# A change to a kernel

A Trainium2 kernel in Tile. Each change is traced through the code before it is run; then its result is given, and at the end why.

## The inputs

From the reference program:

~~~python
D_MODEL = 1024
BATCH = 1
SEQ = 256
DEPTH = 2
CTX_LEN = 256
GRID_W = 64
HEAD_DIM = 64
BRANCH_W = D_MODEL // 2
ATT_HEADS = BRANCH_W // HEAD_DIM
ATT_KV_HEADS = 2
ATT_GROUP = ATT_HEADS // ATT_KV_HEADS
WINDOW = 128
BLOCK = 128
ROPE_BASE = 10000.0
NEG_INF = -1e30
RWKV_HEADS = BRANCH_W // HEAD_DIM
RWKV_W = RWKV_HEADS * HEAD_DIM
W_LORA = 64
A_LORA = 64
G_LORA = 128
DECAY_SCALE = 0.606531
GN_EPS = 64e-5
S5_W = BRANCH_W
S5_GROUP_CH = 16
S5_GROUPS = S5_W // S5_GROUP_CH
S5_STATE = 64
D_FF = 2816
FFN_RES = 0.5
N_BRANCH = 3
N_MOD = 9
ALPHA = (2.0 * DEPTH) ** 0.25
BETA = (8.0 * DEPTH) ** -0.25
LN_EPS = 1e-6
ATT_Q = ATT_HEADS * HEAD_DIM
ATT_KV = ATT_KV_HEADS * HEAD_DIM
ATT_IN = ATT_Q + 2 * ATT_KV
RWKV_IN = 3 * RWKV_W + 2 * W_LORA + A_LORA + G_LORA
N_IN = ATT_IN + RWKV_IN + S5_W + N_BRANCH * D_MODEL
F32 = jnp.float32
kernel_name = 'hybrid_dit_gqa_rwkv7_s5_block'
~~~

The reference program's inputs, by name, type and shape:

~~~text
x: float32 [1, 256, 1024]
c: float32 [1, 1024]
ctx: float32 [1, 256, 1024]
c_ctx: float32 [1024]
w_ada: float32 [2, 1024, 9216]
b_ada: float32 [2, 9216]
ln_g: float32 [2, 3, 1024]
ln_b: float32 [2, 3, 1024]
ffn_w_in: float32 [2, 2, 1024, 5632]
ffn_w_out: float32 [2, 2, 2816, 1024]
w_in: float32 [2, 1024, 6208]
attn_sink: float32 [2, 8]
rwkv_mu: float32 [2, 1856]
rwkv_w0: float32 [2, 2, 512]
rwkv_w2: float32 [2, 2, 64, 512]
rwkv_a0: float32 [2, 512]
rwkv_a2: float32 [2, 64, 512]
rwkv_g2: float32 [2, 128, 512]
rwkv_k_k: float32 [2, 512]
rwkv_k_a: float32 [2, 512]
rwkv_r_k: float32 [2, 8, 64]
rwkv_gn_g: float32 [2, 512]
rwkv_gn_b: float32 [2, 512]
s5_a_re: float32 [2, 2, 32, 64]
s5_a_im: float32 [2, 2, 32, 64]
s5_log_step: float32 [2, 2, 32]
s5_b_re: float32 [2, 32, 64, 16]
s5_b_im: float32 [2, 32, 64, 16]
s5_c_re: float32 [2, 32, 16, 64]
s5_c_im: float32 [2, 32, 16, 64]
s5_d: float32 [2, 512]
s5_glu_w: float32 [2, 512, 512]
s5_glu_b: float32 [2, 512]
branch_proj: float32 [2, 3, 512, 1024]
w_out: float32 [2, 1024, 1024]
~~~

## The kernel

This version passes the check below. Parts that the changes do not touch are left out, as marked.

~~~python
import math
from contextlib import ExitStack, nullcontext
import numpy as np
import concourse.bass as bass
import concourse.tile as tile
from concourse import mybir
from concourse._compat import with_exitstack
F32 = mybir.dt.float32
F32R = mybir.dt.float32r
AF = mybir.ActivationFunctionType
ALU = mybir.AluOpType
PSUM = bass.MemoryType.PSUM
DRAM = bass.MemoryType.DRAM
D = 1024
SEQ = 256
DEPTH = 2
DFF = 2816
NF = DFF // 128
ALPHA = (2.0 * DEPTH) ** 0.25
FFN_RES = 0.5
# ... lines 21 to 32 stand in the diff
        self.uid = 0
# ... lines 34 to 45 stand in the diff
    def wide(self):
        return self.ps.tile([P, 2, 512], F32, name=self.n("pw"), tag="pw", bufs=self.nwide)
    def q(self, tag, bufs):
        return self.qp.tile([P, 512], F32, name=self.n(tag), tag=tag, bufs=bufs)
    def s(self, tag, bufs, dtype=F32):
        pool = self.ep if tag in EARLY else self.sp
        return pool.tile([P, 512], dtype, name=self.n(tag), tag=tag, bufs=bufs)
    def late(self, base, tag="late", bufs=12):
        return self.sp.tile([P, 512], F32, name=self.n(base), tag=tag, bufs=bufs)
    def load_x(self, src, after=None):
        nc, xt = self.nc, []
# ... lines 57 to 64 left out
    def n(self, base):
        self.uid += 1
        return f"{base}_{self.uid}"
    def slot(self, dtype=F32, base="s"):
        return self.sp.tile([P, 512], dtype, name=self.n(base), tag="s")
    def big(self, n, base):
        return self.sp.tile([P, n], F32, name=self.n(base), tag=base, bufs=1)
    def acc(self):
# ... lines 73 to 92 stand in the diff
        nc = self.nc
        with self.tc.issue_after(self.mm) if first and self.mm is not None else nullcontext():
            nc.tensor.matmul(ps, wh, xh, start=first, stop=False)
        nc.tensor.matmul(ps, wh, xl, start=False, stop=False)
# ... lines 97 to 99 left out
    def sum(self, ps, ws, xs):
        for i, (w, x) in enumerate(zip(ws, xs)):
            self.mm3(ps, *w, *x, i == 0, i == len(ws) - 1)
    def rsqrt(self, out, var, eps):
        nc = self.nc
        shape = list(out.shape)
# ... lines 106 to 110 left out
def ada(k, w_ada_l, b_ada_l, cond, groups, dst, rows_dram):
    nc = k.nc
    for chunks in groups:
# ... lines 114 to 135 stand in the diff
        pt = k.tmp()
        for i in range(4):
            nc.tensor.transpose(pt[:, i * P:i * P + m], rows[:m, i * P:(i + 1) * P], k.ident[:m, :m])
        for ci, ch in enumerate(chunks):
# ... lines 140 to 144 left out
    st = k.tp.tile([P, 2, 6], F32, name=k.n("bs"), tag="bs", bufs=4)
# ... lines 146 to 155 left out
class Modulate:
    def __init__(self, k, mods, shift, scale):
        self.k, self.mods, self.shift = k, mods, shift
# ... lines 159 to 161 left out
    def stream(self, s, xt):
        k, nc = self.k, self.k.nc
        nrm = []
        for t in xt:
            ag, r = ln_stats(k, t)
            nb = k.tp.tile([P, 1], F32, name=k.n("nb"), tag="nb", bufs=4)
            nc.vector.scalar_tensor_tensor(nb, ag[:, 0:1], -1.0, r, ALU.mult, ALU.mult)
            nt = [k.slot(base="nrm") for _ in range(2)]
# ... lines 170 to 175 stand in the diff
            for j in range(2):
# ... lines 177 to 185 stand in the diff
    for h in halves:
        t = k.late(base, *(("gate", 2) if base == "gate" else ()))
        k.nc.scalar.dma_start(t, src_row[h * 512:(h + 1) * 512].rearrange("(o n) -> o n", o=1).broadcast_to([P, 512]))
        out.append(t)
    return out
class Residual:
    def __init__(self, k, xt, gates, g_row, b_row, res):
        self.k, self.xt, self.res = k, xt, res
        self.gates = {(s, h): bcast_rows(k, gates[s], "gate", (h,))[0] for h in range(2) for s in range(len(gates))}
        self.g = bcast_rows(k, g_row, "g_bc")
        self.b = bcast_rows(k, b_row, "b_bc")
        self.st = {}
    def half(self, i, h, ps):
        k, nc = self.k, self.k.nc
        t = k.slot(base="rt")
        nc.vector.scalar_tensor_tensor(t, ps, self.res, self.gates[i // 2, h], ALU.mult, ALU.mult)
        x = self.xt[i][h]
        nc.vector.scalar_tensor_tensor(x, x, ALPHA, t, ALU.mult, ALU.add)
        if i not in self.st:
            self.st[i] = k.tp.tile([P, 2, 6], F32, name=k.n("rbs"), tag="rbs", bufs=6)
        nc.vector.bn_stats(self.st[i][:, h, :], x)
    def finish(self, i):
        k, nc = self.k, self.k.nc
        ag, r = ln_aggr(k, self.st[i])
        for h in range(2):
# ... lines 211 to 275 stand in the diff
C = 64
NCH = 8
PF = dict(mu=0, w0=15, a0=23, kk=27, ka=31, rk=35, gg=39, gb=43, d=47, gl=51)
NPF = 55
def load_pf(k, l, a):
    nc = k.nc
    rows = k.tp.tile([NPF, P], F32, name=k.n("pfr"), tag="pfr", bufs=1)
# ... lines 283 to 291 left out
    pt = k.tmp()
    nc.tensor.transpose(pt[:, :NPF], rows, k.ident[:NPF, :NPF])
    pf = k.tp.tile([P, NPF + 19], F32, name=k.n("pf"), tag="pf", bufs=2)
    nc.vector.tensor_copy(pf[:, :NPF], pt[:, :NPF])
    nc.vector.tensor_scalar(pf[:, NPF:NPF + 15], pf[:, 0:15], 0.5, None, ALU.mult)
# ... lines 297 to 302 stand in the diff
    ws = k.columns(w, c)
    ps = k.acc()
    for kk in range(8):
        k.mm3(ps[:, :tok], *ws[kk], uh[kk][:, :tok], ul[kk][:, :tok], kk == 0, kk == 7)
# ... lines 307 to 320 stand in the diff
    return o
# ... lines 322 to 339 stand in the diff
        return self.pf[:, c:c + 1]
    def prep(self, p, res):
        k, nc, pf, tok, ns = self.k, self.k.nc, self.pf, self.tok, self.ns
        cs = slice(p * P, (p + 1) * P)
# ... lines 344 to 357 stand in the diff
        sq = k.s("tm", 2)
        nc.scalar.activation(sq, kk, AF.Square)
        ss = k.tmp()
        nc.tensor.matmul(ss, k.ones_bd, sq, start=True, stop=True)
        nc.scalar.activation(sq, ss, AF.Sqrt, bias=k.eps12)
# ... lines 363 to 367 left out
        nc.scalar.activation(av, pa, AF.Sigmoid, bias=self.col("a0", p))
# ... lines 369 to 379 left out
        AR, BK = [], []
        pc = k.tp.tile([P, 2, NCH], F32, name=k.n("pc"), tag="pc", bufs=2)
        ch = lambda ap: ap.rearrange("p (n c) -> p n c", c=C)
# ... lines 383 to 422 left out
    def front(self, pr):
        k, nc = self.k, self.k.nc
        AR, BK = pr["AR"], pr["BK"]
        G = [[k.sp.tile([P, 8, 128], F32, name=k.n("G"), tag="G", bufs=8) for _ in range(2)] for _ in range(2)]
        Gv = lambda u, h: G[u // 8][h][:, u % 8]
        for st in range(2):
# ... lines 429 to 441 left out
        for st in range(2):
# ... lines 443 to 468 left out
        pr.update(G=Gv, X0=X0)
        for _ in range(4):
            yield 2
    def back(self, pr):
        k, nc = self.k, self.k.nc
        BK, Gv, X0 = pr["BK"], pr["G"], pr["X0"]
        BT, Z = [], []
        for st in range(2):
# ... lines 477 to 516 left out
        mb = lambda m: m[:, None, :].broadcast_to([P, 8, C])
# ... lines 518 to 552 left out
    def chain(self, pr):
        k, nc = self.k, self.k.nc
        AR, G = pr["AR"], pr["G"]
        o = pr["o"] = k.s("o", 1)
        S = None
        for st in range(2):
            out = st == 1 or self.ctx_out
            for n in range(4):
                Z = pr["Z"][2 * st + n // 2].rearrange("p (n d h c) -> p n d h c", n=2, d=2, h=2)[:, n % 2]
                BT = lambda d, h: pr["BT"][st][h][:, (2 * n + d) * C:(2 * n + d) * C + C]
                u0 = 8 * st + 2 * n
                py = k.tmp()
                for d in range(2):
# ... lines 566 to 575 stand in the diff
                pu = k.tmp()
# ... lines 577 to 598 left out
                    Sn = k.sp.tile([P, 128], F32, name=k.n("S"), tag="S", bufs=2)
# ... lines 600 to 627 left out
    def finish(self, pr):
        k, nc, p, n = self.k, self.k.nc, pr["p"], self.tok
        o = pr["o"]
        pm = k.tmp()
        nc.tensor.matmul(pm[:, :n], k.ones_bd, o[:, :n], start=True, stop=True)
        dv = k.s("tm", 2)
        nc.vector.scalar_tensor_tensor(dv[:, :n], pm[:, :n], -1.0 / 64, o[:, :n], ALU.mult, ALU.add)
        nc.scalar.activation(o[:, :n], dv[:, :n], AF.Square)
        pv = k.tmp()
        nc.tensor.matmul(pv[:, :n], k.ones_bd, o[:, :n], start=True, stop=True)
        nc.scalar.activation(o[:, :n], pv[:, :n], AF.Sqrt, bias=k.epsgn, scale=1.0 / 64)
        nc.vector.reciprocal(o[:, :n], o[:, :n])
        nc.vector.tensor_tensor(dv[:, :n], dv[:, :n], o[:, :n], ALU.mult)
        nc.vector.tensor_scalar(dv[:, :n], dv[:, :n], self.col("gg", p), self.col("gb", p), ALU.mult, ALU.add)
        nc.gpsimd.tensor_tensor(dv[:, :n], dv[:, :n], pr["bonus"][:, :n], ALU.add)
        lg = k.sp.tile([P, P], F32, name=k.n("lg"), tag="lg", bufs=1)
        nc.sync.dma_start(lg, self.a["rwkv_g2"][self.l][:, p * P:(p + 1) * P])
        pg = k.tmp()
        nc.tensor.matmul(pg[:, :n], lg, self.glo[:, :n], start=True, stop=True)
        nc.vector.tensor_tensor(dv[:, :n], dv[:, :n], pg[:, :n], ALU.mult)
# ... lines 648 to 654 stand in the diff
            yield from both(self.back(pr[p]), self.prep(p + 1, pr[p + 1]))
            yield from both(self.chain(pr[p]), self.front(pr[p + 1]))
            self.finish(pr[p])
            yield
        yield from both(self.back(pr[2]), self.prep(3, pr[3]))
    def last(self):
        pr = self.pr
        yield from both(self.chain(pr[2]), self.front(pr[3]))
        self.finish(pr[2])
        yield from self.back(pr[3])
# ... lines 665 to 670 stand in the diff
        yield c
    yield from b
def split_slot(k, v, n=512):
    nc = k.nc
    hi, lo = k.uslot(), k.uslot()
# ... lines 676 to 722 left out
    V = k.nc.vector
# ... lines 724 to 735 left out
def s5_tables(k, l, a, res):
    nc = k.nc
    tab = k.dp.tile([P, 32, 5, 128], F32, name=k.n("s5tab"), tag=f"s5tab{l}")
    slot = k.late
    half = lambda base: k.late(base)[:, :256]
    nat = slot("s5n")
    n6 = nat.rearrange("p (x c) -> p x c", c=64)
    are, aim, mag, th, t1, t2, lr, li = (n6[:64, i] for i in range(8))
    nat2 = slot("s5m")
    m6 = nat2.rearrange("p (x c) -> p x c", c=64)
    sn, cs, cr, ci, den = (m6[:64, i] for i in range(5))
# ... lines 747 to 750 left out
    V, G = nc.vector, nc.gpsimd
# ... lines 752 to 785 left out
    pt = k.tmp()
# ... lines 787 to 792 left out
    sc = slot("s5s")
# ... lines 794 to 798 left out
    lo = 1
# ... lines 800 to 810 left out
    for x, src in enumerate((pr, pi)):
# ... lines 812 to 819 left out
    Br, Bi, br, bi, t = (slot("s5b") for _ in range(5))
    v3 = lambda x: x.rearrange("p (g c) -> p g c", c=16)
    for x, src in ((Br, "s5_b_re"), (Bi, "s5_b_im")):
# ... lines 823 to 826 left out
    CT = []
    for src in ("s5_c_re", "s5_c_im"):
# ... lines 829 to 832 left out
        pt = k.tmp()
# ... lines 834 to 837 left out
        CT.append(v3(ct))
    ed = k.dp.tile([32, 16, 240], F32, name=k.n("s5ed"), tag="s5ed")
    def twice(x, g):
# ... lines 841 to 855 stand in the diff
        V.tensor_tensor(v4(wo[1]), tb(oq[1]), cb(CT[0]), ALU.mult)
        V.tensor_tensor(v4(t2), tb(oq[0]), cb(CT[1]), ALU.mult)
# ... lines 858 to 904 stand in the diff
    res.update(tab=tab, last=last)
    yield
class S5:
# ... lines 908 to 911 left out
    def put_u(self, q, ps):
        k, nc = self.k, self.k.nc
        s = k.q("st", 2)
        nc.scalar.copy(s.rearrange("p (t j) -> p t j", t=8), ps.rearrange("p (j t) -> p t j", t=8))
        nc.sync.dma_start(self.ud[:, q * 128:q * 128 + 128, :].rearrange("t p j -> p t j"), s.rearrange("p (t j) -> p t j", t=8))
# ... lines 917 to 925 left out
        for blk in range(4):
# ... lines 927 to 941 left out
        k, V, x4 = self.k, self.k.nc.vector, self.x4
# ... lines 943 to 952 left out
        for blk in range(4):
# ... lines 954 to 965 left out
        for blk in range(4):
# ... lines 967 to 1029 left out
    row, col = (t // 64).astype(np.float32), (t % 64).astype(np.float32)
    pos = np.where((d % 64 < 32)[:, None], row[None, :], col[None, :]).astype(np.float32)
    ang = (pos * inv[d % 16][:, None]).astype(np.float32)
    q, kk = np.arange(128)[:, None], np.arange(128)[None, :]
# ... lines 1034 to 1036 left out
class Attention:
    def __init__(self, k, l, a, zd, acst, ctx_out):
        self.k, self.l, self.a, self.zd, self.acst, self.ctx_out = k, l, a, zd, acst, ctx_out
        self.yd = k.dp.tile([512, 512], F32, name=k.n("atty"), tag=f"atty{l}")
    def load(self, i, n=512):
        t = self.k.q("attz", 4)
        self.k.nc.sync.dma_start(t[:, :n], self.zd[i * P:(i + 1) * P, :n])
        return t
# ... lines 1045 to 1053 left out
    def run(self):
        k, nc, ctx_out, l, a = self.k, self.k.nc, self.ctx_out, self.l, self.a
# ... lines 1056 to 1079 left out
        for p in range(4):
# ... lines 1081 to 1117 left out
                yield 1 + 4 * nb / 4
            y = k.q("ay", 2)
# ... lines 1120 to 1141 stand in the diff
    def load(self, yd):
        k = self.k
        for p in range(4):
            t = k.q("yu", 3)
            k.nc.sync.dma_start(t[:, :self.tok], yd[p * P:(p + 1) * P, :self.tok])
            yield t
    def branch(self, b, y):
        k, nc, tok = self.k, self.k.nc, self.tok
        parts = []
# ... lines 1151 to 1153 left out
        first = not self.m
        for f in range(8):
# ... lines 1156 to 1163 left out
            if first:
                self.m.append(k.uslot(F32, "m"))
                nc.vector.tensor_tensor(self.m[f][:, :tok], sg[:, :tok], ps[:, :tok], ALU.mult)
            else:
# ... lines 1168 to 1174 stand in the diff
    w_in = a["w_in"][l]
    zd = k.dp.tile([768, 512], F32, name=k.n("zatt"), tag=f"zatt{l}")
    gd = k.dp.tile([24, P, 512], F32, name=k.n("gates"), tag=f"gates{l}")
    s5 = S5(k, l)
    att = Attention(k, l, a, zd, acst, ctx_out)
# ... lines 1180 to 1205 stand in the diff
        for c in att.run():
            next(st, None)
            next(st, None)
            yield c
        yield from st
        yield from s5.read(tab)
    def project():
        yield from mg.branch(0, mg.load(att.yd))
# ... lines 1214 to 1240 stand in the diff
        parts = []
        for t in mg.m:
            hi, lo = (k.sp.tile([P, 512], F32R, name=k.n("mp"), tag="mp", bufs=16) for _ in range(2))
            nc.scalar.copy(hi[:, :tok], t[:, :tok])
            nc.gpsimd.tensor_tensor(lo[:, :tok], t[:, :tok], hi.bitcast(F32)[:, :tok], ALU.subtract)
            parts.append((hi, lo))
        gates_ = [mrows[s, 5 * D:6 * D] for s in range(ns)]
        xt = k.load_x(src)
# ... lines 1249 to 1263 stand in the diff
            nc.gpsimd.memset(z, 0.0)
            for t in k.sysr:
                nc.scalar.dma_start(t.rearrange("x s u t -> (x s) (u t)"), z)
        k.l8 = [k.cp.tile([P, 2, 2, 32], F32, name=f"l8_{i}", tag=f"l8_{i}") for i in range(DEPTH)]
        cond = k.cp.tile([P, 8, 32], F32, name="cond", tag="cond")
# ... lines 1269 to 1273 left out
        mods = [k.cp.tile([P, 2, 72], F32, name=f"mods{i}", tag=f"mods{i}") for i in range(DEPTH)]
        mrows = [k.dp.tile([2, 9 * D], F32, name=f"mrows{i}", tag=f"mrows{i}") for i in range(DEPTH)]
        xd = k.dp.tile([4, P, D], F32, name="xd", tag="xd")
        k.pf = [None] * DEPTH
        tabs = [None] * DEPTH
        def ada_all(l, groups):
            return ada(k, a["w_ada"][l], a["b_ada"][l], cond, groups, mods[l], mrows[l])
# ... lines 1281 to 1287 stand in the diff
            for i in range(2):
                for h in range(2):
                    nc.sync.dma_start(xd[2 * s + i][:, h * 512:h * 512 + 512], x[i][h])
        u = None
# ... lines 1292 to 1306 stand in the diff
                ag = ada_all(0, [B_, C_, D_, E_]) if l == 0 else iter(())
                def side(f):
                    next(tg, None)
                    next(ag, None)
                    next(ag, None)
                def before(l=l):
# ... lines 1313 to 1316 left out
                    tabs[l] = res["tab"]
                    with tc.issue_after(getattr(res["last"], "ins", res["last"])):
                        return k.load_x(xdram if l else xin)
# ... lines 1320 to 1334 stand in the diff
                    next(ag, None)
                def before(l=l):
                    for _ in ag:
                        pass
                    return k.load_x(src)
                def close(s, x, l=l):
# ... lines 1341 to 1355 stand in the diff
        's5_d', 's5_glu_w', 's5_glu_b', 'branch_proj', 'w_out']
# ... lines 1357 to 1369 left out
    for name, parts in (("cst", rwkv_consts()), ("acst", att_consts())):
        arr = np.concatenate([np.asarray(p, np.float32) for _, p in parts], 1)
        tables.append((put(name, arr), [(n, p.shape[1]) for n, p in parts]))
# ... lines 1373 to 1377 left out
~~~

## The check

Each version is built for the chip and then run in the instruction-level simulator with its race detector on. The run must end, and the outputs must be finite and agree with the reference within bounds. A version can fail by a data race, a semaphore race, a deadlock, NaN or inf, wrong values, a read of memory that it has not written, or a refusal by the build. The simulator fills memory that was never written with NaN and refuses most reads of bytes that still belong to an earlier tile. Tile gives a tile its slot at its first write; tiles of one tag take their slots in the order in which the code first writes them, while other ready work may be reordered; a deadlock over slots is found when the kernel is built.

## Change 1, to the kernel above

~~~diff
--- before.py
+++ after.py
@@ -21,12 +21,15 @@
 LN_EPS = 1e-6
 P = 128
 HIGH = 300
+WB, NWA = (3, 3, 3), 5
+HELD, NFIRST, AHEAD = 8, 5, 600
 EARLY = ("AR", "BK", "bo", "v", "tm", "glo")
 class Ctx:
     def __init__(self, ctx, tc):
         self.tc, self.nc = tc, tc.nc
         nc = self.nc
         self.cp = ctx.enter_context(tc.tile_pool(name="consts", bufs=1))
+        self.wp = self.pool(ctx, "w")
         self.up = ctx.enter_context(tc.tile_pool(name="u", bufs=16))
         self.tp = ctx.enter_context(tc.tile_pool(name="tiny", bufs=2))
         self.dp = ctx.enter_context(tc.tile_pool(name="dram", bufs=1, space=DRAM))
@@ -34,12 +37,13 @@
         self.mm = None
     def pool(self, es, name, bufs=1):
         return es.enter_context(self.tc.tile_pool(name=name, bufs=bufs, reuse_waits="tile"))
-    def weights(self, es, name, bufs, width=1024):
-        self.wp, self.wb, self.wn = self.pool(es, f"w_{name}"), bufs, width
-    def pools(self, es, name, slots, wbufs, nacc, width=1024):
-        self.psum(es, name, nacc)
+    def pools(self, es, name, slots, wbufs=None):
         self.sp = self.pool(es, f"s_{name}", slots)
-        self.weights(es, name, wbufs, width)
+        self.more_weights(es, name, wbufs)
+    def more_weights(self, es, name, bufs):
+        self.wps, self.wi = [(self.wp, WB)], 0
+        if bufs:
+            self.wps.append((self.pool(es, f"w_{name}"), bufs))
     def psum(self, es, name, nacc, nwide=0):
         self.ps = es.enter_context(self.tc.tile_pool(name=f"ps_{name}", bufs=3, space=PSUM, reuse_waits="tile"))
         self.nacc, self.nwide, self.ntmp = nacc, nwide, 8 - nacc - 2 * nwide
@@ -73,20 +77,24 @@
         return self.ps.tile([P, 512], F32, name=self.n("acc"), tag="acc", bufs=self.nacc)
     def tmp(self):
         return self.ps.tile([P, 512], F32, name=self.n("pt"), tag="pt", bufs=self.ntmp)
-    def split_w(self, src):
+    def split_w(self, src, ahead=0, held=False):
+        with self.tc.high_priority(offset=ahead) if ahead else nullcontext():
+            return self.split(src, ahead and self.wi % 2, held)
+    def split(self, src, aside, held):
         nc = self.nc
-        k, n = src.shape[1:]
-        raw, hi, lo = (self.wp.tile([P, self.wn], dt, name=self.n(tag), tag=tag, bufs=b)
-                       for tag, dt, b in zip(("wr", "wh", "wl"), (F32, F32R, F32R), self.wb))
-        nc.sync.dma_start(raw.rearrange("p (k n) -> p k n", k=k), src)
+        pool, bufs = self.wps[self.wi % len(self.wps)]
+        self.wi += 1
+        raw, hi, lo = (self.slot(dt, tag) if held and tag != "wr" else pool.tile([P, 512], dt, name=self.n(tag), tag=tag, bufs=b)
+                       for tag, dt, b in zip(("wr", "wh", "wl"), (F32, F32R, F32R), bufs))
+        nc.sync.dma_start(raw.rearrange("p (k n) -> p k n", k=src.shape[1]), src)
         nc.scalar.copy(hi, raw)
-        nc.vector.tensor_tensor(lo, raw, hi.bitcast(F32), ALU.subtract)
+        (nc.gpsimd if aside else nc.vector).tensor_tensor(lo, raw, hi.bitcast(F32), ALU.subtract)
         return hi, lo
-    def columns(self, w, c, n=P):
+    def columns(self, w, c, n=P, ahead=0):
         v = w.rearrange("(k p) n -> p k n", p=P)
-        out, step = [], self.wn // n
+        out, step = [], 512 // n
         for k0 in range(0, v.shape[1], step):
-            hi, lo = self.split_w(v[:, k0:k0 + step, c:c + n])
+            hi, lo = self.split_w(v[:, k0:k0 + step, c:c + n], ahead)
             out += [(hi[:, i * n:i * n + n], lo[:, i * n:i * n + n]) for i in range(step)]
         return out
     def mm3(self, ps, wh, wl, xh, xl, first, last):
@@ -114,22 +122,18 @@
         ps = k.tmp()
         n = len(chunks)
         m = 32 * n
-        bt = k.wp.tile([P, 512], F32, name=k.n("mb"), tag="mb", bufs=1)
+        bt = k.sp.tile([P, 512], F32, name=k.n("mb"), tag="mb", bufs=1)
         for ci, ch in enumerate(chunks):
             nc.sync.dma_start(bt[32 * ci:32 * ci + 32, :],
                               b_ada_l[ch * 512:(ch + 1) * 512].rearrange("(o n) -> o n", o=1).broadcast_to([32, 512]))
         for kk in range(8):
-            ws = []
-            for ci in range(0, n, 2):
-                w = k.wp.tile([P, 1024], F32, name=k.n("wa"), tag="wa", bufs=k.wb[3])
-                nc.sync.dma_start(w, w_ada_l[kk * P:(kk + 1) * P, chunks[ci] * 512:chunks[ci] * 512 + 1024])
-                ws.append(w)
-            for ci in range(n):
-                nc.tensor.matmul(ps[32 * ci:32 * ci + 32, :], cond[:, kk, :], ws[ci // 2][:, ci % 2 * 512:ci % 2 * 512 + 512],
-                                 start=(kk == 0), stop=(kk == 7))
+            for ci, ch in enumerate(chunks):
+                w = k.sp.tile([P, 512], F32, name=k.n("wa"), tag="wa", bufs=NWA)
+                nc.sync.dma_start(w, w_ada_l[kk * P:(kk + 1) * P, ch * 512:ch * 512 + 512])
+                nc.tensor.matmul(ps[32 * ci:32 * ci + 32, :], cond[:, kk, :], w, start=(kk == 0), stop=(kk == 7))
             if kk < 7:
                 yield
-        rows = k.wp.tile([P, 512], F32, name=k.n("mrow"), tag="mrow", bufs=1)
+        rows = bt
         nc.vector.tensor_tensor(rows[:m], ps[:m], bt[:m], ALU.add)
         for ci, ch in enumerate(chunks):
             nc.sync.dma_start(rows_dram[:, ch * 512:(ch + 1) * 512], rows[32 * ci:32 * ci + 2, :])
@@ -170,6 +174,9 @@
             for h in range(2):
                 nc.scalar.activation(nt[h], t[h], AF.Identity, bias=nb, scale=r)
             nrm.append(nt)
+        return lambda: self.features(s, nrm)
+    def features(self, s, nrm):
+        k, nc = self.k, self.k.nc
         sl = slice(s * 256, s * 256 + 256)
         for f in range(8):
             pt = k.tmp()
@@ -177,9 +184,12 @@
                 nc.tensor.transpose(pt[:, j * P:(j + 1) * P], nrm[j][f // 4][:, (f % 4) * P:(f % 4 + 1) * P], k.ident)
             hi, lo = self.u[0][f][:, sl], self.u[1][f][:, sl]
             sc, sh = self.sc1[:, s, f:f + 1], self.mods[:, s, self.shift * 8 + f:self.shift * 8 + f + 1]
-            v = k.sp.tile([P, 256], F32, name=k.n("v"), tag="v", bufs=3)
+            v = k.sp.tile([P, 256], F32, name=k.n("v"), tag="v", bufs=2)
             nc.scalar.activation(hi, pt[:, :256], AF.Identity, bias=sh, scale=sc)
-            nc.vector.tensor_scalar(v, pt[:, :256], sc, sh, ALU.mult, ALU.add)
+            if f % 2:
+                nc.scalar.activation(v, pt[:, :256], AF.Identity, bias=sh, scale=sc)
+            else:
+                nc.vector.tensor_scalar(v, pt[:, :256], sc, sh, ALU.mult, ALU.add)
             nc.gpsimd.tensor_tensor(lo, v, hi.bitcast(F32), ALU.subtract)
 def bcast_rows(k, src_row, base, halves=(0, 1)):
     out = []
@@ -211,65 +221,81 @@
             x = self.xt[i][h]
             nc.vector.scalar_tensor_tensor(x, x, ag[:, 0:1], self.g[h], ALU.subtract, ALU.mult)
             nc.vector.scalar_tensor_tensor(x, x, r, self.b[h], ALU.mult, ALU.add)
-def ffn(k, side, before, mods, mrows, base, w1, w2, g_row, b_row, u, close, nstream=2):
+def first_sums(k, w, cols, u, nstream, then):
+    k.more_weights(None, None, None)
+    sums = [k.acc() for _ in cols]
+    for c, ps in zip(cols, sums):
+        k.sum(ps[:, :256], k.columns(w, c, ahead=AHEAD), [(h[:, :256], l[:, :256]) for h, l in zip(*u)])
+    if then:
+        with k.tc.issue_after(k.mm):
+            then()
+    return sums
+def other_sums(k, w, cols, u, sums):
+    for c, ps in zip(cols, sums):
+        k.sum(ps[:, 256:], k.columns(w, c), [(h[:, 256:], l[:, 256:]) for h, l in zip(*u)])
+        yield ps
+FFN_COLS = [part * DFF + f * P for f in range(NF) for part in range(2)]
+def ffn(k, first, side, before, mods, mrows, base, w1, w2, g_row, b_row, u, close, nstream=2):
     nc = k.nc
     ntok = 256 * nstream
-    uh, ul = u
-    hh, hl = [], []
-    for f in range(NF):
-        ws, pss = [k.columns(w1, part * DFF + f * P) for part in range(2)], [k.acc() for _ in range(2)]
-        for sl in [slice(256 * s, 256 * s + 256) for s in range(nstream)] if f == 0 else [slice(0, ntok)]:
-            for part in range(2):
-                k.sum(pss[part][:, sl], ws[part], [(h[:, sl], l[:, sl]) for h, l in zip(uh, ul)])
+    hh, hl, sums = [], [], {}
+    def elementwise(f):
+        g, v = (sums.pop(2 * f + part) for part in range(2))
         sg = k.slot(base="sg")
-        nc.scalar.activation(sg[:, :ntok], pss[0][:, :ntok], AF.Silu)
-        nc.vector.tensor_tensor(sg[:, :ntok], sg[:, :ntok], pss[1][:, :ntok], ALU.mult)
+        nc.scalar.activation(sg[:, :ntok], g[:, :ntok], AF.Silu)
+        nc.vector.tensor_tensor(sg[:, :ntok], sg[:, :ntok], v[:, :ntok], ALU.mult)
         h_hi, h_lo = k.slot(F32R, "hh"), k.slot(F32R, "hl")
         nc.scalar.copy(h_hi[:, :ntok], sg[:, :ntok])
         nc.gpsimd.tensor_tensor(h_lo[:, :ntok], sg[:, :ntok], h_hi.bitcast(F32)[:, :ntok], ALU.subtract)
         hh.append(h_hi)
         hl.append(h_lo)
         side(f)
+    ready = other_sums(k, w1, FFN_COLS, u, first) if nstream > 1 else iter(first)
+    for i, c in enumerate(FFN_COLS):
+        sums[i] = next(ready) if i < len(first) else drain(gemm_T(k, u, w1, c, ntok))
+        if i % 2:
+            elementwise(i // 2)
     xt = before()
     gates = [mrows[s, (base + 2) * D:(base + 3) * D] for s in range(nstream)]
     r = Residual(k, xt, gates, g_row, b_row, FFN_RES)
-    down(k, r, hh, hl, w2, nstream, close)
-def down(k, r, hh, hl, w, nstream, close):
+    return down(k, r, hh, hl, w2, nstream, close, HELD)
+def down(k, r, hh, hl, w, nstream, close, nheld):
     nc = k.nc
     wv = w.rearrange("(f p) n -> p f n", p=P)
     nf, nt = len(hh), 2 * nstream
-    for half in range(2):
-        accs = [k.acc() for _ in range(nt)]
-        step = k.wn // 512
-        tiles = [(f, min(step, nf - f)) for f in range(0, nf, step)]
-        def products(ws, f0, n, i):
-            tk = slice(i * P, (i + 1) * P)
-            for j in range(n):
-                f, sl = f0 + j, slice(j * 512, j * 512 + 512)
-                wh, wl = ws[0][:, sl], ws[1][:, sl]
-                nc.tensor.matmul(accs[i], hh[f][:, tk], wh, start=f == 0, stop=False)
-                nc.tensor.matmul(accs[i], hh[f][:, tk], wl, start=False, stop=False)
-                nc.tensor.matmul(accs[i], hl[f][:, tk], wh, start=False, stop=f == nf - 1)
-        load = lambda f, n: k.split_w(wv[:, f:f + n, half * 512:half * 512 + 512])
-        ntail = k.wb[1] if half and nstream > 1 else 0
-        for t in tiles[:len(tiles) - ntail]:
-            ws = load(*t)
-            for i in range(nt):
-                products(ws, *t, i)
-        if not half:
-            for i in range(nt):
-                r.half(i, half, accs[i])
-            continue
-        tail = [(load(*t), *t) for t in tiles[len(tiles) - ntail:]]
-        for s in range(nstream):
-            for i in (2 * s, 2 * s + 1):
-                for t in tail:
-                    products(*t, i)
-            for i in (2 * s, 2 * s + 1):
-                r.half(i, half, accs[i])
-            for i in (2 * s, 2 * s + 1):
-                r.finish(i)
-            close(s, r.xt[2 * s:2 * s + 2])
+    accs, count = {}, {}
+    def products(ws, h, f, tiles):
+        for i in tiles:
+            n = count[i, h] = count.get((i, h), 0) + 1
+            if n == 1:
+                accs[i, h] = k.acc()
+            tk, ps = slice(i * P, (i + 1) * P), accs[i, h]
+            nc.tensor.matmul(ps, hh[f][:, tk], ws[0], start=n == 1, stop=False)
+            nc.tensor.matmul(ps, hh[f][:, tk], ws[1], start=False, stop=False)
+            nc.tensor.matmul(ps, hl[f][:, tk], ws[0], start=False, stop=n == nf)
+        for i in tiles:
+            if count[i, h] == nf:
+                r.half(i, h, accs[i, h])
+    nkept = len(k.wps) * min(b[1] for _, b in k.wps)
+    todo = [(h, f) for h in range(2) for f in range(nf)]
+    ntail = min(nkept + nheld, 2 * nf)
+    tail = []
+    for j, (h, f) in enumerate(todo):
+        left = len(todo) - j
+        ws = k.split_w(wv[:, f:f + 1, h * 512:h * 512 + 512], 0 if left > ntail else AHEAD, nkept < left <= ntail)
+        if left > ntail:
+            products(ws, h, f, range(nt))
+        else:
+            tail.append((ws, h, f))
+    for i in range(nt):
+        for t in tail:
+            products(*t, (i,))
+        r.finish(i)
+        if i % 2:
+            then = close(i // 2, r.xt[i - 1:i + 1])
+            if then and i < nt - 1:
+                then()
+    return then
 ATT_IN = 768
 DECAY = 0.606531
 GN_EPS = 64e-5
@@ -297,6 +323,12 @@
     nc.vector.tensor_scalar(pf[:, 0:15], pf[:, 0:15], -1.0, 1.0, ALU.mult, ALU.add)
     nc.vector.tensor_scalar(pf[:, NPF + 15:NPF + 19], pf[:, PF["ka"]:PF["ka"] + 4], -1.0, 1.0, ALU.mult, ALU.add)
     return pf
+def drain(g):
+    while True:
+        try:
+            next(g)
+        except StopIteration as e:
+            return e.value
 def gemm_T(k, u, w, c, tok=512):
     nc = k.nc
     uh, ul = u
@@ -307,14 +339,14 @@
         if kk % 2 and kk < 7:
             yield tok / 400
     return ps
-def shift_mix(k, ps, pf, row, ns=2, tag=None):
+def shift_mix(k, ps, pf, row, ns=2):
     nc = k.nc
     zm = k.qp.tile([P, 2, 258], F32, name=k.n("zm"), tag="zm", bufs=1)
     nc.gpsimd.memset(zm[:, :, 0:1], 0.0)
     nc.gpsimd.memset(zm[:, :, 257:258], 0.0)
     p2 = ps.rearrange("p (s t) -> p s t", s=2)[:, :ns]
     nc.scalar.activation(zm[:, :ns, 1:257], p2, AF.Copy, scale=pf[:, NPF + row:NPF + row + 1])
-    o = (k.s if tag[0] in ("v", "glo") else k.q)(*tag)
+    o = k.q("st", 2)
     o2 = o.rearrange("p (s t) -> p s t", s=2)[:, :ns]
     nc.vector.scalar_tensor_tensor(o2, p2, pf[:, row:row + 1], zm[:, :ns, 0:256], ALU.mult, ALU.add)
     nc.gpsimd.tensor_tensor(o2, o2, zm[:, :ns, 2:258], ALU.add)
@@ -322,18 +354,30 @@
 class Rwkv:
     def __init__(self, k, l, a, u, w_in, pf, ctx_out):
         self.k, self.l, self.a, self.u, self.w, self.pf, self.ctx_out = k, l, a, u, w_in, pf, ctx_out
-        self.ns = 1 + ctx_out
+        self.ns, self.left = 1 + ctx_out, 15
         self.tok = 256 * self.ns
         self.yd = k.dp.tile([512, 512], F32, name=k.n("rwy"), tag=f"rwy{l}")
+        self.zd = k.dp.tile([15, P, 512], F32, name=k.n("rwz"), tag=f"rwz{l}")
+    def columns(self):
+        k, nc = self.k, self.k.nc
+        for i in (12, 13, 14, 4, 0, 8, 5, 1, 9, 6, 2, 10, 7, 3, 11):
+            ns = self.ns if i < 4 or i == 14 else 2
+            c = ATT_IN + (i * P if i < 14 else 1728)
+            ps = yield from gemm_T(k, self.u, self.w, c, 256 * ns)
+            o = shift_mix(k, ps, self.pf, i, ns)
+            nc.sync.dma_start(self.zd[i, :, :256 * ns], o[:, :256 * ns])
+            self.left -= 1
+            yield End(ns / 1.6)
+    def mixed(self, i, tag, bufs, ns=2):
+        k = self.k
+        t = (k.s if tag in ("v", "glo") else k.q)(tag, bufs)
+        k.nc.sync.dma_start(t[:, :256 * ns], self.zd[i, :, :256 * ns])
+        return t
     def common(self):
-        k, nc, u, pf, tok = self.k, self.k.nc, self.u, self.pf, self.tok
-        ps = yield from gemm_T(k, u, self.w, ATT_IN + 1536)
-        self.wlo = shift_mix(k, ps, pf, 12, tag=("lo", 2))
+        nc, tok = self.k.nc, self.tok
+        self.wlo, self.alo = self.mixed(12, "lo", 2), self.mixed(13, "lo", 2)
+        self.glo = self.mixed(14, "glo", 1, self.ns)
         nc.scalar.activation(self.wlo, self.wlo, AF.Tanh)
-        ps = yield from gemm_T(k, u, self.w, ATT_IN + 1664)
-        self.alo = shift_mix(k, ps, pf, 13, tag=("lo", 2))
-        ps = yield from gemm_T(k, u, self.w, ATT_IN + 1728, tok)
-        self.glo = shift_mix(k, ps, pf, 14, self.ns, tag=("glo", 1))
         nc.scalar.activation(self.glo[:, :tok], self.glo[:, :tok], AF.Sigmoid)
     def col(self, name, i):
         c = PF[name] + i
@@ -344,14 +388,7 @@
         lw = k.qp.tile([P, 2, P], F32, name=k.n("lw"), tag="lw", bufs=2)
         nc.sync.dma_start(lw[:, 0], self.a["rwkv_w2"][self.l].rearrange("d r c -> (d r) c")[:, cs])
         nc.sync.dma_start(lw[:64, 1], self.a["rwkv_a2"][self.l][:, cs])
-        zk = yield from gemm_T(k, self.u, self.w, ATT_IN + 512 + p * P)
-        kx = shift_mix(k, zk, pf, 4 + p, tag=("z", 2))
-        yield
-        zr = yield from gemm_T(k, self.u, self.w, ATT_IN + p * P, tok)
-        r = shift_mix(k, zr, pf, p, ns, tag=("z", 2))
-        yield
-        zv = yield from gemm_T(k, self.u, self.w, ATT_IN + 1024 + p * P)
-        v = shift_mix(k, zv, pf, 8 + p, tag=("v", 2))
+        kx, r, v = self.mixed(4 + p, "z", 2), self.mixed(p, "z", 2, ns), self.mixed(8 + p, "v", 2)
         yield
         kk = k.q("kk", 2)
         nc.vector.tensor_scalar(kk, kx, self.col("kk", p), None, ALU.mult)
@@ -566,10 +603,10 @@
                     for h in range(2):
                         rows, opp = slice(64 * h, 64 * h + 64), slice(64 - 64 * h, 128 - 64 * h)
                         o_ = py[opp, d * C:(d + 1) * C]
+                        nc.tensor.matmul(o_, G(u0 + d, h)[rows, 0:64], Z[rows, d, h], start=True, stop=S is None)
                         if S is not None:
                             nc.tensor.matmul(o_, AR[d][st][rows, n * 128:n * 128 + C], S[rows, d * C:(d + 1) * C],
-                                             start=True, stop=False)
-                        nc.tensor.matmul(o_, G(u0 + d, h)[rows, 0:64], Z[rows, d, h], start=S is None, stop=True)
+                                             start=False, stop=True)
                 yield 1.5
                 Y = k.sp.tile([P, 128], F32, name=k.n("Y"), tag="Y", bufs=2)
                 nc.scalar.copy(Y, py[:, :128])
@@ -648,7 +685,7 @@
         nc.sync.dma_start(self.yd[p * P:(p + 1) * P, :n], dv[:, :n])
     def first(self):
         pr = self.pr = [{} for _ in range(4)]
-        yield from self.common()
+        self.common()
         yield from self.prep(0, pr[0])
         yield from self.front(pr[0])
         for p in range(2):
@@ -665,6 +702,9 @@
         yield from self.chain(pr[3])
         self.finish(pr[3])
         yield
+def seq(*gs):
+    for g in gs:
+        yield from g
 def both(a, b):
     for c in a:
         next(b, None)
@@ -841,15 +881,15 @@
         lhs = k.tp.tile([P, 2, 16], F32, name=k.n("s5l"), tag="l", bufs=6)
         G.tensor_copy(lhs, v3(x)[:, g:g + 1].broadcast_to([P, 2, 16]))
         return lhs.rearrange("p x c -> p (x c)")
-    for blk in range(16):
-        g0 = blk * 2
+    sh = [P, 2, 8, 16]
+    v4 = lambda x: x.rearrange("p (g t c) -> p g t c", t=8, c=16)
+    halves = lambda t: (t[:, :256], t[:, 256:])
+    def state_out(g0):
         gs = slice(g0, g0 + 2)
-        sh = [P, 2, 8, 16]
-        v4 = lambda x: x.rearrange("p (g t c) -> p g t c", t=8, c=16)
         tb = lambda q: q[:, :, gs].rearrange("p t g -> p g t")[:, :, :, None].broadcast_to(sh)
         cb = lambda c: c[:, gs, None, :].broadcast_to(sh)
-        wo = [half("s5wo") for _ in range(2)]
-        t1, t2 = half("s5t"), half("s5t")
+        wo = halves(k.late("s5wo"))
+        t1, t2 = halves(k.late("s5t"))
         V.tensor_tensor(v4(wo[0]), tb(oq[0]), cb(CT[0]), ALU.mult)
         V.tensor_tensor(v4(t1), tb(oq[1]), cb(CT[1]), ALU.mult)
         G.tensor_tensor(wo[0], wo[0], t1, ALU.subtract)
@@ -858,47 +898,55 @@
         V.scalar_tensor_tensor(wo[1], wo[1], -1.0, t2, ALU.mult, ALU.subtract)
         for x in range(2):
             nc.sync.dma_start(tab[:, gs, 3 + x, :], wo[x].rearrange("p (g c) -> p g c", g=2))
-        nci = k.tp.tile([P, 2, 16], F32, name=k.n("nci"), tag="l", bufs=6)
-        V.tensor_scalar(nci, CT[1][:, gs], -1.0, None, ALU.mult)
-        pf_, pb_ = k.tmp(), k.tmp()
-        for gi in range(2):
-            g = g0 + gi
-            q = slice(32 * gi, 32 * gi + 32)
-            for x, bx in enumerate((br, bi)):
-                lhs = twice(bx, g)
-                w = v4(wo[x])[:, gi]
-                st = dict(start=(x == 0), stop=(x == 1), skip_group_check=True)
-                nc.tensor.matmul(pf_[q, 0:112], lhs[0:64], w[0:64, 0:7], **st)
-                nc.tensor.matmul(pb_[q, 0:112], lhs[64:128], w[64:128, 1:8], **st)
-        pz = k.tmp()
-        for gi in range(2):
-            g = g0 + gi
-            q = slice(32 * gi, 32 * gi + 32)
-            for x, bx in enumerate((br, bi)):
-                nc.tensor.matmul(pz[q, 0:16], twice(bx, g), (CT[0][:, g] if x == 0 else nci[:, gi]), start=(x == 0), stop=(x == 1))
-        e = half("s5e")
-        nc.scalar.copy(e[:64, 0:112], pb_[:64, 0:112])
-        nc.scalar.copy(e[:64, 112:128], pz[:64, 0:16])
-        nc.scalar.copy(e[:64, 128:240], pf_[:64, 0:112])
-        for gi in range(2):
-            nc.scalar.dma_start(ed[g0 + gi], e[32 * gi:32 * gi + 16, :240])
-        ws = [half("s5wi") for _ in range(2)]
+        return wo
+    def state_in(g0):
+        gs = slice(g0, g0 + 2)
+        tb = lambda q: q[:, :, gs].rearrange("p t g -> p g t")[:, :, :, None].broadcast_to(sh)
         bb = lambda x: v3(x)[:, gs, None, :].broadcast_to(sh)
-        t1, t2 = half("s5t"), half("s5t")
+        wt = k.late("s5wi")
+        ws = halves(wt)
+        t1, t2 = halves(k.late("s5t"))
         V.tensor_tensor(v4(ws[0]), tb(wq[0]), bb(br), ALU.mult)
         V.tensor_tensor(v4(t1), tb(wq[1]), bb(bi), ALU.mult)
         G.tensor_tensor(ws[0], ws[0], t1, ALU.subtract)
         V.tensor_tensor(v4(ws[1]), tb(wq[0]), bb(bi), ALU.mult)
         V.tensor_tensor(v4(t2), tb(wq[1]), bb(br), ALU.mult)
         G.tensor_tensor(ws[1], ws[1], t2, ALU.add)
+        return wt
+    def convolution(g0, wo):
+        nci = k.tp.tile([P, 2, 16], F32, name=k.n("nci"), tag="l", bufs=6)
+        V.tensor_scalar(nci, CT[1][:, g0:g0 + 2], -1.0, None, ALU.mult)
+        pf_, pb_, pz = k.tmp(), k.tmp(), k.tmp()
+        for gi in range(2):
+            q = slice(32 * gi, 32 * gi + 32)
+            for x, bx in enumerate((br, bi)):
+                lhs = twice(bx, g0 + gi)
+                w = v4(wo[x])[:, gi]
+                st = dict(start=(x == 0), stop=(x == 1), skip_group_check=True)
+                nc.tensor.matmul(pf_[q, 0:112], lhs[0:64], w[0:64, 0:7], **st)
+                nc.tensor.matmul(pb_[q, 0:112], lhs[64:128], w[64:128, 1:8], **st)
+                nc.tensor.matmul(pz[q, 0:16], lhs, (CT[0][:, g0 + gi] if x == 0 else nci[:, gi]), **st)
+        e = k.late("s5e")
+        nc.scalar.copy(e[:64, 0:112], pb_[:64, 0:112])
+        nc.scalar.copy(e[:64, 112:128], pz[:64, 0:16])
+        nc.scalar.copy(e[:64, 128:240], pf_[:64, 0:112])
+        for gi in range(2):
+            nc.scalar.dma_start(ed[g0 + gi], e[32 * gi:32 * gi + 16, :240])
+    def transposed(g0, ws):
         pt = k.tmp()
+        for i in range(4):
+            nc.tensor.transpose(pt[:, i * 128:i * 128 + 128], ws[:, i * 128:i * 128 + 128], k.ident)
+        nc.scalar.copy(ws, pt)
         for x in range(2):
-            for gi in range(2):
-                nc.tensor.transpose(pt[:, (2 * x + gi) * 128:(2 * x + gi) * 128 + 128], ws[x][:, gi * 128:gi * 128 + 128], k.ident)
-        for x in range(2):
-            wi = half("s5wt")
-            nc.scalar.copy(wi, pt[:, x * 256:x * 256 + 256])
-            nc.sync.dma_start(tab[:, gs, 1 + x, :], wi.rearrange("p (g c) -> p g c", g=2))
+            nc.sync.dma_start(tab[:, g0:g0 + 2, 1 + x, :], ws[:, x * 256:x * 256 + 256].rearrange("p (g c) -> p g c", g=2))
+    done = None
+    for g0 in range(0, 34, 2):
+        now = (state_out(g0), state_in(g0)) if g0 < 32 else None
+        if done:
+            with k.tc.issue_after(k.mm):
+                convolution(g0 - 2, done[0])
+                transposed(g0 - 2, done[1])
+        done = now
         yield
     for t in range(8):
         last = nc.sync.dma_start(tab[16 * t:16 * t + 16, :, 0, :], ed[:, :, (7 - t) * 16:(7 - t) * 16 + 128].rearrange("g c x -> c g x"))
@@ -1120,22 +1168,21 @@
             nc.vector.tensor_copy(y[:, :nq * P], py[:, :nq * P])
             nc.sync.dma_start(self.yd[p * P:(p + 1) * P, :nq * P], y[:, :nq * P])
             yield
+class End(float):
+    pass
 def weave(k, main, filler, ratio, drain=True, ahead=HIGH):
-    due = 0.0
+    due, f = 0.0, End()
     while True:
         with k.tc.high_priority(offset=ahead):
             c = next(main, StopIteration)
         if c is StopIteration:
             break
         due += ratio * (1.0 if c is None else c)
-        while due > 0:
-            c = next(filler, StopIteration)
-            if c is StopIteration:
-                break
-            due -= 1.0 if c is None else c
-    if drain:
-        for _ in filler:
-            pass
+        while due > 0 and f is not StopIteration:
+            f = next(filler, StopIteration)
+            due -= 1.0 if f is None or f is StopIteration else f
+    while f is not StopIteration and (drain or not isinstance(f, End)):
+        f = next(filler, StopIteration)
 class Merge:
     def __init__(self, k, l, a, gd, tok):
         self.k, self.l, self.a, self.gd, self.tok, self.m = k, l, a, gd, tok, []
@@ -1168,7 +1215,8 @@
                 nc.vector.tensor_tensor(sg[:, :tok], sg[:, :tok], ps[:, :tok], ALU.mult)
                 nc.gpsimd.tensor_tensor(self.m[f][:, :tok], self.m[f][:, :tok], sg[:, :tok], ALU.add)
             yield
-def mixer(k, l, a, u, src, mods, mrows, acst, tab, ctx_out, spill):
+MIX_COLS = [2624 + q * P for q in range(4)] + [i * P for i in (4, 5, 0, 1, 2, 3)]
+def mixer(k, first, l, a, u, src, mods, mrows, acst, tab, ctx_out, spill):
     nc, tc = k.nc, k.tc
     ns = 1 + ctx_out
     tok = 256 * ns
@@ -1180,26 +1228,23 @@
     mg = Merge(k, l, a, gd, tok)
     pf = k.pf[l]
     def columns():
-        ws, ps = k.columns(w_in, 2624), k.acc()
-        for sl in (slice(0, 256), slice(256, 512)):
-            k.sum(ps[:, sl], ws, [(h[:, sl], l_[:, sl]) for h, l_ in zip(*u)])
-        s5.put_u(0, ps)
-        yield 5
-        for q in range(1, 4):
-            s5.put_u(q, (yield from gemm_T(k, u, w_in, 2624 + q * P)))
-        for i in (4, 5, 0, 1, 2, 3):
-            n = tok if i < 4 else 512
-            ps = yield from gemm_T(k, u, w_in, i * P, n)
+        ready = other_sums(k, w_in, MIX_COLS, u, first)
+        for i, c in enumerate(MIX_COLS):
+            n = tok if c < 512 else 512
+            ps = next(ready) if i < len(first) else drain(gemm_T(k, u, w_in, c, n))
+            if i < 4:
+                s5.put_u(i, ps)
+                continue
             t = k.q("st", 2)
             nc.vector.tensor_copy(t[:, :n], ps[:, :n])
-            nc.sync.dma_start(zd[i * P:(i + 1) * P, :n], t[:, :n])
+            nc.sync.dma_start(zd[c:c + P, :n], t[:, :n])
     def gates():
         for i in range(24):
             ps = yield from gemm_T(k, u, w_in, 3136 + i * P, tok)
             t = k.q("st", 2)
             nc.scalar.activation(t[:, :tok], ps[:, :tok], AF.Sigmoid)
             nc.sync.dma_start(gd[i, :, :tok], t[:, :tok])
-            yield tok / 400
+            yield End(tok / 400)
     def local():
         yield from s5.drive(tab)
         st = s5.states()
@@ -1214,27 +1259,30 @@
         ge = s5.gelu(pf)
         yield
         yield from mg.branch(2, s5.glu(a, pf, ge, tok))
-    gt = gates()
     with ExitStack() as es:
-        k.weights(es, f"mix{l}", (3, 3, 3), 512)
+        k.more_weights(es, f"mix{l}", None)
         with ExitStack() as e2:
+            k.sp, k.qp = k.pool(e2, f"s5{l}"), k.pool(e2, f"att{l}")
+            columns()
+            k.sums.close()
             k.psum(e2, f"mixa{l}", 2, 2)
-            k.sp, k.qp = k.pool(e2, f"s5{l}"), k.pool(e2, f"att{l}")
-            for _ in columns():
-                pass
-            weave(k, local(), gt, W0[l], False)
+            rw = Rwkv(k, l, a, u, w_in, pf, ctx_out)
+            dense = seq(rw.columns(), gates())
+            weave(k, local(), dense, W0[l], False)
+            while rw.left:
+                next(dense)
         with ExitStack() as e2:
             k.psum(e2, f"mixr{l}", 2)
             k.sp, k.ep = k.pool(e2, f"rwl{l}"), k.pool(e2, f"rwe{l}")
-            rw = Rwkv(k, l, a, u, w_in, pf, ctx_out)
             with ExitStack() as e3:
                 k.qp = k.pool(e3, f"prep{l}")
-                weave(k, rw.first(), gt, W1[l])
+                weave(k, rw.first(), dense, W1[l])
             with ExitStack() as e3:
                 k.qp = k.pool(e3, f"proj{l}")
                 weave(k, rw.last(), project(), W2[l])
+    k.psum(k.sums, f"mixb{l}", 5)
     with ExitStack() as es:
-        k.pools(es, f"mixb{l}", 18, (3, 3, 3), 4, 512)
+        k.pools(es, f"mixb{l}", 22, (3, 3, 3))
         k.qp = k.pool(es, f"mrg{l}")
         for _ in mg.branch(1, mg.load(rw.yd)):
             pass
@@ -1249,15 +1297,17 @@
         r = Residual(k, xt, gates_, a["ln_g"][l, 1], a["ln_b"][l, 1], 1.0)
         md = Modulate(k, mods, 6, 7)
         def close(s, x):
-            md.stream(s, x)
             spill(s, x)
-        down(k, r, [p[0] for p in parts], [p[1] for p in parts], a["w_out"][l], ns, close)
-        return md.u
+            return md.stream(s, x)
+        then = down(k, r, [p[0] for p in parts], [p[1] for p in parts], a["w_out"][l], ns, close, 2)
+        return md.u, first_sums(k, a["ffn_w_in"][l, 1], FFN_COLS[:NFIRST], md.u, ns, then if ns > 1 else then())
 W0, W1, W2 = (0.5, 0.5), (0.3, 0.3), (1.0, 1.0)
 def full(tc, cst, acst, a, out):
     nc = tc.nc
     with ExitStack() as ctx:
         k = Ctx(ctx, tc)
+        k.sums = ctx.enter_context(ExitStack())
+        k.psum(k.sums, "ffa0", 5)
         setup_consts(k, cst[0], cst[1])
         with tc.tile_pool(name="zero", bufs=1, reuse_waits="tile") as zp:
             z = zp.tile([P, 2048], F32, name="zero", tag="zero")
@@ -1281,7 +1331,7 @@
         def feats(l):
             k.pf[l] = load_pf(k, l, a)
         A_, B_, C_, D_, E_ = [0, 1, 2, 3], [4, 5, 6, 7], [8, 9, 10, 11], [12, 13, 14, 15], [16, 17]
-        FB, FW = ((2, 2, 2, 3), (3, 3, 3, 0)), 1024
+        FB = ((2, 2, 2), (3, 3, 3))
         xin = [a["x"][0, 0:P], a["x"][0, P:2 * P], a["ctx"][0, 0:P], a["ctx"][0, P:2 * P]]
         xdram = [xd[i] for i in range(4)]
         def spill(s, x):
@@ -1292,15 +1342,15 @@
         for l in range(DEPTH):
             ctx_out = l < DEPTH - 1
             with ExitStack() as es:
-                k.pools(es, f"ffa{l}", 46, FB[l], 5, FW)
+                k.pools(es, f"ffa{l}", 46, FB[l])
                 if l == 0:
                     xt = k.load_x(xin)
                     for _ in ada_all(0, [A_]):
                         pass
                     md = Modulate(k, mods[l], 0, 1)
                     for s in range(2):
-                        md.stream(s, xt[2 * s:2 * s + 2])
-                    u = md.u
+                        md.stream(s, xt[2 * s:2 * s + 2])()
+                    u, first = md.u, []
                 feats(l)
                 res = {}
                 tg = s5_tables(k, l, a, res)
@@ -1320,15 +1370,16 @@
                 def close(s, x, l=l):
                     if s == 0:
                         close.md = Modulate(k, mods[l], 3, 4)
-                    close.md.stream(s, x)
                     if s == 0 or l < DEPTH - 1:
                         spill(s, x)
-                ffn(k, side, before, mods[l], mrows[l], 0, a["ffn_w_in"][l, 0], a["ffn_w_out"][l, 0], a["ln_g"][l, 0], a["ln_b"][l, 0], u, close)
+                    return close.md.stream(s, x)
+                then = ffn(k, first, side, before, mods[l], mrows[l], 0, a["ffn_w_in"][l, 0], a["ffn_w_out"][l, 0], a["ln_g"][l, 0], a["ln_b"][l, 0], u, close)
                 u = close.md.u
+                first = first_sums(k, a["w_in"][l], MIX_COLS[:NFIRST], u, 2, then)
             src = [xdram[i] if i < 2 or ctx_out else None for i in range(4)]
-            u = mixer(k, l, a, u, src, mods[l], mrows[l], acst, tabs[l], ctx_out, spill)
+            u, first = mixer(k, first, l, a, u, src, mods[l], mrows[l], acst, tabs[l], ctx_out, spill)
             with ExitStack() as es:
-                k.pools(es, f"ffb{l}", 46, FB[l], 5, FW)
+                k.pools(es, f"ffb{l}", 46, FB[l])
                 ag = ada_all(1, [A_, B_, C_, D_, E_]) if l == 0 else iter(())
                 def side(f):
                     next(ag, None)
@@ -1341,15 +1392,16 @@
                     if l < DEPTH - 1:
                         if s == 0:
                             close.md = Modulate(k, mods[l + 1], 0, 1)
-                        close.md.stream(s, x)
                         spill(s, x)
+                        return close.md.stream(s, x)
                     else:
                         for i in range(2):
                             for h in range(2):
                                 nc.sync.dma_start(out[i * P:(i + 1) * P, h * 512:h * 512 + 512], x[i][h])
-                ffn(k, side, before, mods[l], mrows[l], 6, a["ffn_w_in"][l, 1], a["ffn_w_out"][l, 1], a["ln_g"][l, 2], a["ln_b"][l, 2], u, close, 1 + ctx_out)
+                then = ffn(k, first, side, before, mods[l], mrows[l], 6, a["ffn_w_in"][l, 1], a["ffn_w_out"][l, 1], a["ln_g"][l, 2], a["ln_b"][l, 2], u, close, 1 + ctx_out)
                 if ctx_out:
                     u = close.md.u
+                    first = first_sums(k, a["ffn_w_in"][l + 1, 0], FFN_COLS[:NFIRST], u, 2, then)
 _INS = ['x', 'c', 'ctx', 'c_ctx', 'w_ada', 'b_ada', 'ln_g', 'ln_b', 'ffn_w_in', 'ffn_w_out', 'w_in', 'attn_sink',
         'rwkv_mu', 'rwkv_w0', 'rwkv_w2', 'rwkv_a0', 'rwkv_a2', 'rwkv_g2', 'rwkv_k_k', 'rwkv_k_a', 'rwkv_r_k',
         'rwkv_gn_g', 'rwkv_gn_b', 's5_a_re', 's5_a_im', 's5_log_step', 's5_b_re', 's5_b_im', 's5_c_re', 's5_c_im',
~~~

### Trace

1. The hunks in order:
   - `Ctx`: one lasting pool `w` (tags wr/wh/wl, 3 each, 2 KiB tiles), plus a phase pool; `split` alternates them and may place hi/lo in tag `s`.
   - `ada`: `wa` (5) and `mb` move to `sp`; `rows = bt`.
   - `stream` returns a closure; `features` holds the transposes; `v` has 2 buffers.
   - `first_sums`/`other_sums`, `ffn`, `down`: five acc banks carried across phases; tail with held weights.
   - `shift_mix`, `Rwkv`: fifteen columns go through DRAM `zd`.
   - `chain`: the two matmuls swap.
   - `s5_tables`: one-step software pipeline.
   - `weave`: stops at `End`.
   - `mixer`/`full`: PSUM pool held in `k.sums`.

2. Pool `w` and tail counts. In ffa0 `wps` holds (3,3,3) and (2,2,2), so `nkept` = 2·2 = 4 and `ntail` = 12. Of 44 jobs, 32 run at once (half 0, then half 1 f=0..9); the tail is f=10..21. Held jobs satisfy 4 < left ≤ 12, eight of them; the last four alternate pools, two tiles in each. In layer 1, `nkept` = 6 and `ntail` = 14, three tiles per pool against 3 buffers. In mixb nf=8 and the tail is 6+2 = 8, all of half 1. Every count reaches nf exactly once per (i,h), so `stop` and `r.half` fall on the last product.

3. Can held weights exhaust tag `s` (46)? hh/hl take 44. In ffa0, f=0..9 finish half 1 before the tail, freeing 20: 24 + 16 held + 1 rt + 4 nrm = 45. In ffa1, f=0..7 finish: 28 + 16 = 44, plus rt and 4 nrm = 49, over 46. Is that a cycle? Stream 0's second nrm pair waits for an hh or held tile, and those end with tile 3's products. The products of tiles 2 and 3 need no `s` slot, and their accs were first written at f=0. They are ready work and may pass the waiting transposes, because no issue edge holds them behind those transposes. The slots free, so overlap is lost but nothing locks.

4. acc banks. `psum(..., 5)` gives 5 acc and 3 pt. Half 0 holds four; half 1's four follow `r.half(i, 0)`. `first_sums` then asks for five, obtained as `r.half(i, 1)` reads finish. In `ffn` with five live, i=1 frees sums 0 and 1 and i=3 frees 2 and 3, before i=5 needs a bank. `other_sums` starts a second group in columns 256:512 of the same bank. Its start clears written-bits, but the first group has already stopped, and the Trainium skill's PSUM page says only bits are cleared, not data. Columns 0:256 survive.

5. Who writes u before `first_sums` reads it? Stream 0's `then()` runs in `down` at i=1 and writes `[:, :256]`, the part read. The second closure writes `[:, 256:]` under `issue_after(k.mm)`, before `other_sums`. With ns=1 the closure is called as an argument, `then if ns > 1 else then()`, so u is complete and `None` is passed. The last ffb returns None and no caller needs it. With one stream `ready = iter(first)`, whose 256 columns are all of `ntok`.

6. `ada` in place: `tensor_tensor(rows[:m], ps[:m], bt[:m])` is an equal-address fp32 update, and `bt` was filled for all m rows by DMA. Chunk ci writes partitions 32ci on; each `w` is now one 512-wide chunk. Arithmetic is unchanged.

7. `Rwkv.columns`. Index i=4+p gives offset 512+128p, i=8+p gives 1024+128p, i=12 gives 1536, 13 gives 1664, 14 is set to 1728; all match the removed offsets and rows. r and glo write `256*ns` columns and are read with the same ns; the others use 512. `while rw.left` exhausts all fifteen before `first()` calls `common()`, now a plain function. `zd` is a Tile DRAM tile, so each write orders its read. `lo` 2, `z` 2, `v` 2 match their use.

8. Does `dense` cross a pool change with a live tile? `weave` with drain False continues until `f` is an `End`; `columns` and `gates` yield `End` only after the DMA out. `rw.left` falls just before such a yield. No acc or `st` tile is used afterwards under the closed pool.

9. `chain`: G·Z now has start=True and stop when S is None; AR·S follows with stop. Each (d,h) group closes before the next. h=0 writes partitions 64..127 and h=1 writes 0..63, so a later start touches only finished groups.

10. `s5_tables`. `convolution` uses three pt while ada's `ps` may hold one, four against three. pf_ and pb_ come first; their remaining matmuls do not depend on pz, and tag `l` needs 1+4 = 5 of 6. They finish, `e` copies pb_, and pz gets its bank. Might `e` itself be blocked in `late`? It stands behind wo(n), t, wi(n), t. wo(n-1) is read only by pf_/pb_ matmuls and its DMAs, needing neither `e` nor pz, so it can free a slot. The other late tiles' total lies in unprinted lines. At g0=32 `now` is None and `done` is flushed; ed is complete before the final DMAs.

11. Transposes: old pt column (2x+gi)·128 equals i·128 on the joined `ws`; `scalar.copy(ws, pt)` then overwrites after the reads. Column order to `tab` is kept. The pz matmuls share `lhs` with base partition 0 and K=128, in their own bank.

12. Space. ffa0: weights, wa, mb/mrow and v were 24+12+4+3 = 43 KiB; now 18+12+10+2+2 = 44. mixb grows by about 25 KiB from a smaller phase: u 32, late 24, gate 4, slots 44, mp 32, weights 36, v 2 make 174, with the mrg pool and constants unprinted, against the roughly 208 the Trainium skill's SBUF page gives. The attention pool gains zm, 2 KiB. PSUM: `k.sums` closes before mixa opens 2+4+2 banks, and reopens after mixr.

13. GpSimd's new subtraction reads and writes SBUF only, and ScalarE's `v` reads PSUM into SBUF; both legal.

14. The riskiest access is the held weights in tag `s` in ffa1, short by three slots; it closes because tile 2 and 3 products need no new slot. Second are the s5 pt and late queues, with partly unprinted totals. No certain fault is found; the forecast is a pass.

Verdict before the run: it passes the check (chance of passing: 79 in 100).

### Result

The version passed the check.

## Why change 1 passed

A near version produced NaN or inf:

~~~text
NonfiniteError: rwz_1257_5459 has 65536 nan elements, 100%
~~~

From that version to this one:

~~~diff
--- before.py
+++ after.py
@@ -355,5 +355,5 @@
     def __init__(self, k, l, a, u, w_in, pf, ctx_out):
         self.k, self.l, self.a, self.u, self.w, self.pf, self.ctx_out = k, l, a, u, w_in, pf, ctx_out
-        self.ns = 1 + ctx_out
+        self.ns, self.left = 1 + ctx_out, 15
         self.tok = 256 * self.ns
         self.yd = k.dp.tile([512, 512], F32, name=k.n("rwy"), tag=f"rwy{l}")
@@ -367,4 +367,5 @@
             o = shift_mix(k, ps, self.pf, i, ns)
             nc.sync.dma_start(self.zd[i, :, :256 * ns], o[:, :256 * ns])
+            self.left -= 1
             yield End(ns / 1.6)
     def mixed(self, i, tag, bufs, ns=2):
@@ -1259,5 +1260,4 @@
         yield
         yield from mg.branch(2, s5.glu(a, pf, ge, tok))
-    gt = gates()
     with ExitStack() as es:
         k.more_weights(es, f"mix{l}", None)
@@ -1268,8 +1268,8 @@
             k.psum(e2, f"mixa{l}", 2, 2)
             rw = Rwkv(k, l, a, u, w_in, pf, ctx_out)
-            rc = rw.columns()
-            weave(k, local(), seq(rc, gt), W0[l], False)
-            for _ in rc:
-                pass
+            dense = seq(rw.columns(), gates())
+            weave(k, local(), dense, W0[l], False)
+            while rw.left:
+                next(dense)
         with ExitStack() as e2:
             k.psum(e2, f"mixr{l}", 2)
@@ -1277,5 +1277,5 @@
             with ExitStack() as e3:
                 k.qp = k.pool(e3, f"prep{l}")
-                weave(k, rw.first(), gt, W1[l])
+                weave(k, rw.first(), dense, W1[l])
             with ExitStack() as e3:
                 k.qp = k.pool(e3, f"proj{l}")
~~~

The fragile place is the handover of half-consumed generators in `mixer`. `weave(k, local(), dense, W0[l], False)` may stop before all fifteen columns are written to `zd`; the rest must still be emitted before `common()` and `prep` read them through `mixed`. The passing code binds `dense = seq(rw.columns(), gates())`, so the generator survives `weave`. `while rw.left: next(dense)` then runs until the count set to 15 and lowered after each DMA is zero, and the same `dense` goes on to `weave(k, rw.first(), dense, W1[l])`.

The near version passed `seq(rc, gt)` as a temporary. When `weave` returned, nothing referred to it, so Python closed it, and closing a generator suspended in `yield from g` closes the inner one too. `for _ in rc: pass` then iterated a finished generator and emitted nothing. The missing columns of `zd` were never written.

The message fits: `rwz` is the name of `zd`, and 65536 = 128 · 512 is one whole column tile, all NaN, as memory never written is filled. The message does not name the reader; likely the DMA in `mixed`. The deciding rule is Python's generator closing, applied to the code; no skill page enters.

On a chip. No chip run of this version is shown, and a pass in the simulator leaves that open.

The trace in hindsight. The forecast was right. Step 7 decided the place where the near version broke: "`while rw.left` exhausts all fifteen before `first()` calls `common()`". Step 8 adds that `weave` stops only at an `End`. Neither says that `dense` must stay referenced, which is what the near version lost, and step 14 ranked the held weights as riskier. Step 10 left the late total to unprinted lines and step 12 left pool sizes open; the pass settles that this build found room and no slot deadlock, including the 49 against 46 of step 3.

To carry over. When a change hands a partly consumed generator from one phase to the next, check that a name keeps the outermost wrapper alive: dropping a `yield from` wrapper closes the inner generator, and a later loop over it silently emits nothing.
